# A change to a kernel

A Trainium2 kernel in raw Bass. Each change is traced through the code before it is run; then its result is given, and at the end why.

## The inputs

From the reference program:

~~~python
D_MODEL = 1024
BATCH = 1
SEQ = 2048
DEPTH = 2
D_MIX = D_MODEL
DN_HEADS = 4
DN_HEAD_K = 128
DN_HEAD_V = 128
DN_QK = DN_HEADS * DN_HEAD_K
DN_V = DN_HEADS * DN_HEAD_V
DN_CONV_DIM = 2 * DN_QK + DN_V
CONV_K = 5
DN_CHUNK = 64
N_DIR = 2
ATT_HEADS = 8
ATT_KV_HEADS = 2
ATT_HEAD_DIM = 64
ATT_Q = ATT_HEADS * ATT_HEAD_DIM
ATT_KV = ATT_KV_HEADS * ATT_HEAD_DIM
Q_BLOCK = 128
ROPE_THETA = 10000.0
GRID_W = 64
EPS = 1e-6
IN_SIZES = (DN_CONV_DIM, DN_V, N_DIR * DN_HEADS, N_DIR * DN_HEADS, ATT_Q, ATT_KV, ATT_KV, ATT_Q)
IN_COLS = sum(IN_SIZES)
kernel_name = "hybrid_deltanet_gqa_axial_encoder"
_drawn_inputs = setup_inputs
def setup_inputs(seed: int = 0) -> dict:
    key = jax.random.key(seed)
    ks = jax.random.split(key, 12)
    f32 = jnp.float32
    x = jax.random.normal(ks[0], (BATCH, SEQ, D_MODEL), f32)
    norm_w = 1.0 + 0.02 * jax.random.normal(ks[1], (DEPTH, D_MODEL), f32)
    w_in = jax.random.normal(ks[2], (DEPTH, D_MODEL, IN_COLS), f32) * D_MODEL ** -0.5
    conv_w = jax.random.normal(ks[3], (DEPTH, CONV_K, DN_CONV_DIM), f32) * CONV_K ** -0.5
    a_log = jnp.log(jax.random.uniform(ks[4], (DEPTH, N_DIR, DN_HEADS), f32, 1.0, 16.0))
    dt = jnp.exp(jax.random.uniform(ks[5], (DEPTH, N_DIR, DN_HEADS), f32, np.log(1e-3), np.log(1e-1)))
    dt_bias = dt + jnp.log(-jnp.expm1(-dt))
    dn_norm_w = 1.0 + 0.02 * jax.random.normal(ks[6], (DEPTH, DN_HEAD_V), f32)
    q_norm_w = 1.0 + 0.02 * jax.random.normal(ks[7], (DEPTH, ATT_HEAD_DIM), f32)
    k_norm_w = 1.0 + 0.02 * jax.random.normal(ks[8], (DEPTH, ATT_HEAD_DIM), f32)
    w_out = jax.random.normal(ks[9], (DEPTH, D_MIX, D_MODEL), f32) * D_MIX ** -0.5
    final_norm_w = 1.0 + 0.02 * jax.random.normal(ks[10], (D_MODEL,), f32)
    return {"x": x, "norm_w": norm_w, "w_in": w_in, "conv_w": conv_w, "a_log": a_log,
            "dt_bias": dt_bias, "dn_norm_w": dn_norm_w, "q_norm_w": q_norm_w, "k_norm_w": k_norm_w,
            "w_out": w_out, "final_norm_w": final_norm_w}
def setup_inputs(seed=0):
    import zlib
    import numpy as np
    out = dict(_drawn_inputs(seed))
    spreads = {}
    factors = {'norm_w': 3.069,
     'dn_norm_w': 4.839,
     'q_norm_w': 8.0,
     'k_norm_w': 8.0,
     'final_norm_w': 2.918}
    for name, (base, spread) in spreads.items():
        noise = np.random.default_rng([zlib.crc32(name.encode()), seed]).standard_normal(out[name].shape)
        drawn = base * np.exp(spread * noise) if base else spread * noise
        out[name] = __import__('jax').numpy.asarray(drawn.astype(out[name].dtype))
    for name, factor in factors.items():
        out[name] = (out[name] * factor).astype(out[name].dtype)
    return out
~~~

## The kernel

This version passes the check below. Parts that the changes do not touch are left out, as marked.

~~~python
from contextlib import ExitStack, contextmanager
import numpy as np
import concourse.bass as bass
from concourse import mybir
P = 128
F32 = mybir.dt.float32
F32R = mybir.dt.float32r
ALU = mybir.AluOpType
ACT = mybir.ActivationFunctionType
AX = mybir.AxisListType
SEQ = 2048
D_MODEL = 1024
DEPTH = 2
KT = D_MODEL // P
NC = SEQ // P
QB = 512
NQ = SEQ // QB
HALF = SEQ // 2
CONV_K = 5
PADW = SEQ + CONV_K - 1
EPS = 1e-6
DN_HEADS = 4
N_DIR = 2
ITEMS = N_DIR * DN_HEADS
# ... lines 25 to 27 left out
DH = 64
SCALE = float(DH) ** -0.5
BLK = 32
N_BLK = P // BLK
M_PAST, M_OFF, M_INCL = range(3)
CONV_TILES = 3 * DN_HEADS
T_V, T_Q, T_K = 0, DN_HEADS, 2 * DN_HEADS
T_AQ = CONV_TILES
T_AK = T_AQ + ATT_HEADS // 2
T_AV = T_AK + 1
T_Z = T_AV + 1
N_TILES = T_Z + 8
WCOLS = KT * P + 8
STATS = T_Z - T_Q
QUARTER = P // 4
# ... lines 43 to 48 stand in the diff
FIRST_BESIDE = (0, 2, 5, 8, 10, 12)
def rope_unit(n):
    pair, quarter = n % PAIR_TILES, n // PAIR_TILES
    return pair, quarter * QB
def unit_stores(n):
    return sum(16 * (8 if rope_unit(m)[0] == PAIR_TILES - 1 else 4) for m in range(n % 2, n + 1, 2))
W_BA = 2 * ITEMS
# ... lines 56 to 64 left out
class Buffers:
    def __init__(self, nc, stack, phase):
        self.nc, self.stack, self.phase = nc, stack, phase
    def sbuf(self, name, shape, dtype=F32):
        return self.stack.enter_context(self.nc.sbuf_tensor(f"{self.phase}_sb_{name}", shape, dtype))
    def banks(self):
        return self.stack.enter_context(self.nc.psum_tensor(f"{self.phase}_banks", [P, 8, QB], F32))
# ... lines 72 to 74 left out
def load_input(nc, a, c):
    names = "squared summed stored " + " ".join(f"x_loaded{k}" for k in range(KT))
    with ExitStack() as stack, semaphores(nc, names) as s:
        b = Buffers(nc, stack, "load")
        x = b.sbuf("x", [P, KT, SEQ])
        sq = b.sbuf("sq", [P, 2, SEQ])
        acc = c.sq_acc
        with nc.Block() as block:
# ... lines 83 to 98 left out
            def _(dve):
                nc.vector.memset(acc[:], 0.0).then_inc(s["summed"], 1)
                for k in range(KT):
                    dve.wait_ge(s["squared"], k + 1)
                    dve.wait_ge(s["summed"], k + 1)
                    nc.vector.tensor_tensor(acc[:], acc[:], sq[:, k % 2, :], ALU.add).then_inc(s["summed"], 1)
def diagonals(inv, n):
    return inv[:, n * NC // NQ:(n + 1) * NC // NQ].unsqueeze(2).broadcast_to([P, NC // NQ, P])
def input_projection(nc, a, c, l):
# ... lines 108 to 114 stand in the diff
        h_hi = b.sbuf("h_hi", [P, KT, SEQ], F32R)
        h_lo = b.sbuf("h_lo", [P, KT, SEQ], F32R)
        pad = b.sbuf("pad", [P, 2, PADW])
        out = b.sbuf("out", [P, 2, SEQ])
        w_raw = b.sbuf("w_raw", [P, 2, WCOLS])
# ... lines 120 to 125 stand in the diff
        ba_w = b.sbuf("ba_w", [P, KT, 2 * W_BA], F32R)
        qk_w = b.sbuf("qk_w", [P, 6])
        x_table = b.sbuf("x_table", [P, NC])
        x_inv = b.sbuf("x_inv", [P, NC])
        small = c.sq_acc
        ps = b.banks()
        pads = pad[:].rearrange("p u n -> p (u n)")
        ab = [pads[:, u * 2 * QB:(u + 1) * 2 * QB].rearrange("p (f t) -> p f t", f=2) for u in range(2)]
        xx = [pads[:, (2 + u) * 2 * QB:(3 + u) * 2 * QB].rearrange("p (f t) -> p f t", f=2) for u in range(2)]
# ... lines 135 to 146 stand in the diff
            @block.sync
            def _(sp):
# ... lines 149 to 176 left out
                def load_unit(n):
                    if n >= ROPE_UNITS:
                        return
                    pair, at = rope_unit(n)
# ... lines 181 to 194 left out
                def store_unit(n):
                    pair, at = rope_unit(n)
                    u, cols = n % 2, slice(at, at + QB)
                    for src, low in ((yy[u], 0), (xx[u], DH)):
                        sp.wait_ge(s["lo" if low else "hi"], n + 1)
                        for half in range(2):
                            rows = slice(low + half * QUARTER, low + (half + 1) * QUARTER)
                            if pair < PAIR_TILES - 1:
                                dst = a.att_q[PAIR_HEADS * pair:PAIR_HEADS * (pair + 1), rows, cols]
                                sp.dma_start(dst.rearrange("h r t -> r h t"), src[:, half, :]) \
                                    .then_inc(s[f"rope_stored{u}"], 16)
                            else:
                                for kv in range(KV_HEADS):
                                    sp.dma_start(a.att_k[kv, rows, cols], src[kv:P:PAIR_HEADS, half, :]) \
                                        .then_inc(s[f"rope_stored{u}"], 16)
                t = ROPE_TILE - 2
# ... lines 211 to 221 stand in the diff
                store_tile(ROPE_TILE - 1)
                for t in range(ROPE_TILE, N_TILES):
# ... lines 224 to 233 left out
            def _(pe):
                for t in range(NC):
                    mm = nc.tensor.matmul(ps[:, 4, t:t + 1], c.sq_acc[:, t * P:(t + 1) * P], c.ones[:, 0:1],
# ... lines 237 to 245 left out
                for k in range(KT):
                    pe.wait_ge(s["h_lo"], k + 1)
                    for part, h in enumerate((h_hi, h_lo)):
                        for n in range(NQ):
                            mm = nc.tensor.matmul(ps[0:2 * W_BA, 4 + n, :], ba_w[:, k, :],
# ... lines 251 to 254 left out
                    for w, h in ((w_hi, h_hi), (w_hi, h_lo), (w_lo, h_hi)):
                        for n in range(NQ):
                            mm = nc.tensor.matmul(ps[:, n, :], w[:, 0, k, :], h[:, k, n * QB:(n + 1) * QB],
                                                  start=(k == 0 and w is w_hi and h is h_hi), stop=(k == KT - 1 and w is w_lo))
                mm.then_inc(s["proj_done"], 2)
                def tile_half(i, u, half, sums=()):
                    t = i * 2 + u
                    pe.wait_ge(s["w_hi"], t + 1)
                    pe.wait_ge(s["w_lo"], t + 1)
                    pe.wait_ge(s["psum_free"], 2 * t + half + 1)
                    between = list(sums)
                    for k in range(KT):
                        for w, h in ((w_hi, h_hi), (w_hi, h_lo), (w_lo, h_hi)):
                            if between:
                                for extra in between.pop(0):
                                    extra()
                            for n in range(2):
                                at = half * HALF + n * QB
                                mm = nc.tensor.matmul(
# ... lines 274 to 288 stand in the diff
                    for u in range(2):
# ... lines 290 to 309 stand in the diff
                        for half in range(2):
                            tile_half(i, u, half)
# ... lines 312 to 323 stand in the diff
                nc.scalar.activation(x_table[:], ps[:, 4, 0:NC], ACT.Sqrt, bias=c.eps[:, 0:1],
                                     scale=1.0 / D_MODEL).then_inc(s["x_root"], 1)
                for n in range(NQ):
                    act.wait_ge(s["spread"], n + 1)
                    nc.scalar.copy(scale[:, n * QB:(n + 1) * QB], ps[:, n, :]).then_inc(s["scale_copied"], 1)
                act.wait_ge(s["small_loaded"], 32)
                nc.scalar.copy(ba_w[:, :, 0:W_BA], ba_raw[:]).then_inc(s["ba_hi"], 1)
# ... lines 331 to 348 left out
                act.sem_inc(s["psum_free"], 2)
                with act.Fori(0, CONV_TILES // 2) as i:
                    for u in range(2):
                        t = i * 2 + u
                        split_hi(t + 1, i + u, 1 - u)
                        for half in range(2):
                            lo = CONV_K // 2 + half * HALF
                            act.wait_ge(s["conv_done"], t + 1)
# ... lines 357 to 363 stand in the diff
                    act.wait_ge(s[f"out_stored{u}"], 16 * i + 16)
                    if squares:
                        act.wait_ge(s["squared"], t + 1)
# ... lines 367 to 382 stand in the diff
            @block.vector
            def _(dve):
                dve.wait_ge(s["x_root"], 1)
                nc.vector.reciprocal(x_inv[:], x_table[:]).then_inc(s["x_inv"], 1)
                dve.wait_ge(s["x_inv"], 1)
                for n in range(NQ):
                    nc.vector.tensor_tensor(scale[:, n * QB:(n + 1) * QB].rearrange("p (c t) -> p c t", t=P),
                                            c.ident[:].unsqueeze(1).broadcast_to([P, NC // NQ, P]), diagonals(x_inv, n),
# ... lines 391 to 424 left out
                with dve.Fori(0, CONV_TILES // 2) as i:
                    for u in range(2):
# ... lines 427 to 434 left out
                        for j in range(CONV_K):
# ... lines 436 to 439 left out
                            if j == 0:
                                nc.vector.tensor_scalar(out[:, u, :], src, taps[:, u, j:j + 1], None, ALU.mult).then_inc(done, 1)
                            else:
                                nc.vector.scalar_tensor_tensor(out=out[:, u, :], in0=src, scalar=taps[:, u, j:j + 1],
                                                               in1=out[:, u, :], op0=ALU.mult, op1=ALU.add).then_inc(done, 1)
# ... lines 445 to 467 stand in the diff
                    w_first, w_second, w_negative = 2 * k, 2 * k + 1, 4 + k
                    dve.wait_ge(s[f"ab_loaded{u}"], 16 * (n // 2 + 1))
                    dve.wait_ge(s["rope_loaded"], 16 * (n // PAIR_TILES + 1))
                    if n >= 2:
                        dve.wait_ge(s[f"rope_stored{u}"], unit_stores(n - 2))
                    for dst, half, src, weight, table in ((xx, 0, 0, w_first, 0), (yy, 0, 1, w_negative, 1),
                                                           (xx, 1, 1, w_second, 0), (yy, 1, 0, w_first, 1)):
                        op = nc.vector.scalar_tensor_tensor(out=dst[u][:, half, :], in0=ab[u][:, src, :],
# ... lines 476 to 478 left out
                def rope_rest(n):
# ... lines 480 to 482 left out
                    nc.vector.tensor_tensor(x, x, y, ALU.add).then_inc(s["added"], 1)
# ... lines 484 to 486 left out
                    nc.vector.tensor_tensor(x, x, factor, ALU.mult).then_inc(s["scaled"], 1)
                    dve.wait_ge(s["scaled"], n + 1)
                    nc.vector.tensor_copy(y.bitcast(F32R), x).then_inc(s["hi"], 1)
# ... lines 490 to 501 stand in the diff
                    for n in range(FIRST_BESIDE[t - ROPE_TILE], FIRST_BESIDE[t - ROPE_TILE] + UNITS_BESIDE[t - ROPE_TILE]):
                        rope_products(n)
# ... lines 504 to 515 stand in the diff
    a.dn_part = dram("dn_part", (NC, P, DN_HEADS, P))
    a.dn_o = dram("dn_o", (DN_HEADS, P, SEQ))
    a.att_o = dram("att_o", (ATT_HEADS, DH, SEQ))
# ... lines 519 to 529 stand in the diff
        low = b.sbuf("low", [P, NC, n_ba])
        beta = b.sbuf("beta", [P, NC, ITEMS])
        pos = b.sbuf("pos", [P, NC, ITEMS])
# ... lines 533 to 535 left out
        ln = b.sbuf("ln", [P, NC, ITEMS])
        inv = b.sbuf("inv", [P, NC, ITEMS])
        g = b.sbuf("g", [P, NC, ITEMS])
        rate = b.sbuf("rate", [P, ITEMS])
        kk = b.sbuf("kk", [P, DN_HEADS, NC])
        rk2 = b.sbuf("rk2", [P, DN_HEADS, NC])
        rows = b.sbuf("rows", [P, P])
        v = b.sbuf("v", [P, SEQ])
        vt = b.sbuf("vt", [P, NC, P])
        ps = b.banks()
        with nc.Block() as block:
# ... lines 547 to 552 stand in the diff
                    sp.dma_start(v[kv * DH:(kv + 1) * DH], a.proj[T_AK + kv].rearrange("(r c) t -> r c t", c=PAIR_HEADS)[:, KV_HEADS:]) \
                        .then_inc(s["v_loaded"], 16)
                sp.wait_ge(s["copied"], 1)
                sp.dma_start(a.b_rows.rearrange("c i t -> (c i) t"), rows[:]).then_inc(s["stored"], 16)
                sp.wait_ge(s["stored"], 16)
                sp.wait_ge(s["v_copied"], NQ)
                sp.dma_start(a.att_v.rearrange("p c k d -> p c (k d)"), vt[:]).then_inc(s["v_stored"], 16)
# ... lines 560 to 570 stand in the diff
                        at = (n * NQ + m) * P
                        mm = nc.tensor.transpose(ps[:, NQ + n, m * P:(m + 1) * P], v[:, at:at + P], c.ident[:])
                    mm.then_inc(s["v_turned"], 1)
                pe.wait_ge(s["dve_step"], 11)
                for d in range(N_DIR):
                    h = slice(d * DN_HEADS, (d + 1) * DN_HEADS)
                    nc.tensor.matmul(ps[:, 1 + d, 0:NC * DN_HEADS], masks[:, d, :], g[:, :, h], start=True, stop=True)
                nc.tensor.matmul(ps[:, 3, 0:NC * ITEMS], c.ones[:], g[:].rearrange("p c i -> p (c i)"),
                                 start=True, stop=True).then_inc(s["summed"], 1)
                pe.wait_ge(s["v_copied"], NQ)
                pe.wait_ge(s["dve_step"], 19)
                nc.tensor.transpose(ps[:, 7, 0:P], c.tok[:, T_BETA].rearrange("p c i -> p (c i)"), c.ident[:]) \
# ... lines 583 to 589 stand in the diff
                act.wait_ge(s["dve_step"], 5)
                nc.scalar.activation(e[:], mag[:], ACT.Exp, scale=-1.0).then_inc(s["act_step"], 1)
                for n in range(NQ):
                    act.wait_ge(s["v_turned"], n + 1)
                    nc.scalar.copy(vt[:, n * NQ:(n + 1) * NQ, :].rearrange("p c d -> p (c d)"), ps[:, NQ + n, :]) \
                        .then_inc(s["v_copied"], 1)
                act.wait_ge(s["dve_step"], 6)
# ... lines 597 to 604 left out
            def _(dve):
                step = s["dve_step"]
                dve.wait_ge(s["ba_turned"], 1)
                parts = ps[:, 0, :].rearrange("p (c w) -> p c w", w=2 * W_BA)
                nc.vector.tensor_copy(low[:], parts[:, :, W_BA:2 * W_BA]).then_inc(step, 1)
                dve.wait_ge(step, 1)
                nc.vector.tensor_tensor(x[:], parts[:, :, 0:W_BA], low[:], ALU.add).then_inc(step, 1)
                dve.wait_ge(step, 2)
                bias = decay[:, 1, :].unsqueeze(1).broadcast_to([P, NC, ITEMS])
                nc.vector.tensor_tensor(u[:], x[:, :, ITEMS:n_ba], bias, ALU.add).then_inc(step, 1)
                dve.wait_ge(step, 3)
                nc.vector.tensor_scalar(pos[:], u[:], 0.0, None, ALU.max).then_inc(step, 1)
                nc.vector.scalar_tensor_tensor(out=mag[:], in0=u[:], scalar=-1.0, in1=u[:], op0=ALU.mult,
                                               op1=ALU.max).then_inc(step, 1)
                dve.wait_ge(s["act_step"], 3)
                dve.wait_ge(step, 5)
                nc.vector.tensor_scalar(u[:], e[:], 1.0, None, ALU.add).then_inc(step, 1)
                dve.wait_ge(step, 6)
                nc.vector.scalar_tensor_tensor(out=g[:], in0=u[:], scalar=-1.0, in1=e[:], op0=ALU.add,
                                               op1=ALU.subtract).then_inc(step, 1)
                nc.vector.reciprocal(inv[:], u[:]).then_inc(step, 1)
                dve.wait_ge(step, 8)
                nc.vector.tensor_tensor(g[:], g[:], inv[:], ALU.mult).then_inc(step, 1)
                dve.wait_ge(step, 9)
                dve.wait_ge(s["act_step"], 4)
                nc.vector.tensor_tensor(ln[:], ln[:], g[:], ALU.subtract).then_inc(s["g_copied"], 1)
                dve.wait_ge(s["g_copied"], 1)
                nc.vector.scalar_tensor_tensor(out=ln[:], in0=ln[:], scalar=1.0, in1=pos[:], op0=ALU.mult,
                                               op1=ALU.add).then_inc(step, 1)
                dve.wait_ge(step, 10)
# ... lines 635 to 645 stand in the diff
                dve.wait_ge(step, 16)
                nc.vector.reciprocal(inv[:], beta[:]).then_inc(step, 1)
                dve.wait_ge(step, 17)
                for d in range(N_DIR):
                    h = slice(d * DN_HEADS, (d + 1) * DN_HEADS)
                    nc.vector.tensor_tensor(c.tok[:, T_BETA, :, h], inv[:, :, h], rk2[:].rearrange("p h c -> p c h"),
                                            ALU.mult).then_inc(step, 1)
# ... lines 653 to 659 left out
                nc.vector.tensor_copy(c.tok[:, T_LOG], g[:]).then_inc(s["g_copied"], 1)
                nc.vector.tensor_tensor(pos[:], mag[:], e[:], ALU.subtract).then_inc(s["g_copied"], 1)
                dve.wait_ge(s["turned"], 1)
                nc.vector.tensor_copy(rows[:], ps[:, 7, 0:P]).then_inc(s["copied"], 1)
# ... lines 664 to 667 left out
CHUNK_ORDER = [n // 2 if n % 2 == 0 else NC - 1 - n // 2 for n in range(NC)]
GROUP_STEPS = [(0, 2), (2, 6), (6, 10), (10, 14), (14, 16)]
# ... lines 670 to 689 left out
class Lanes:
# ... lines 691 to 696 left out
    def raw(self, g):
# ... lines 698 to 708 left out
    def column(self, g, n):
        col, wide = BLK - 1 - n, n + 1
# ... lines 711 to 714 left out
def delta_net(nc, a, c, l):
# ... lines 716 to 721 left out
    with ExitStack() as stack, semaphores(nc, names) as s:
        b = Buffers(nc, stack, "dn")
        pair = lambda name: b.sbuf(name, [P, N_DIR, DN_HEADS, P])
        masks = b.sbuf("masks", [P, N_DIR, 3, P])
# ... lines 726 to 737 left out
        r, se, oa, sq, ot, z, o, first_o, btc, y, am, kk = (room[:, n] for n in range(12))
# ... lines 739 to 743 left out
        ps = b.banks()
        bank = lambda n: ps[:, n, :].rearrange("p (h t) -> p h t", h=DN_HEADS)
        mask = lambda side, kind: masks[:, side, kind, :].unsqueeze(1).broadcast_to([P, DN_HEADS, P])
        heads = lambda side: range(side * DN_HEADS, (side + 1) * DN_HEADS)
        inverse, chain, outer, turned = (lambda side: bank(side)), (lambda side: bank(2 + side)), \
            (lambda side: bank(4 + side)), (lambda side: bank(6 + side))
        with nc.Block() as block:
            @block.sync
            def _(sp):
                def load_kqv(n):
                    if n >= 3:
                        sp.wait_ge(s["vt"], n - 2)
                    at = CHUNK_ORDER[n] * P
                    sp.dma_start(kqv[:, n % 3], a.proj[0:3 * DN_HEADS, :, at:at + P].rearrange("f p t -> p f t")) \
                        .then_inc(s[f"kqv_loaded{n % 3}"], 16)
                def store_blocks(n):
                    third = sum(n >= ready for ready in GROUP_READY)
                    sp.wait_ge(s["w"], n + 1)
                    for k in range(N_BLK):
                        at = slice(k * BLK, (k + 1) * BLK)
                        sp.dma_start(a.w_blk[CHUNK_ORDER[n], :, k].rearrange("h s t -> s h t"), w[at, CHUNK_ORDER[n], :, at]) \
                            .then_inc(s[f"w_stored{third}"], 16)
                def load_lanes(g):
                    first, last = GROUP_STEPS[g]
# ... lines 768 to 779 left out
                def load_beta(g):
                    first, last = GROUP_STEPS[g]
# ... lines 782 to 1120 left out
                        nc.gpsimd.tensor_tensor(tmp, factors, row, ALU.mult).then_inc(s["part"], 1)
                        pool.wait_ge(s["part"], done + 1)
                        nc.gpsimd.tensor_tensor(above, above, tmp, ALU.subtract).then_inc(s["part"], 1)
# ... lines 1124 to 1137 left out
                    nc.gpsimd.tensor_tensor(sq[:, side], o[:, side], o[:, side], ALU.mult).then_inc(s["squared"], 1)
# ... lines 1139 to 1197 left out
                        nc.vector.tensor_tensor(tmp, factors, row, ALU.mult).then_inc(s["part"], 1)
                        dve.wait_ge(s["part"], done + 1)
                        nc.vector.tensor_tensor(above, above, tmp, ALU.subtract).then_inc(s["part"], 1)
# ... lines 1201 to 1249 left out
                    nc.vector.tensor_reduce(mean[:, side, :], sq[:, side], AX.X, ALU.add).then_inc(s["summed"], 1)
# ... lines 1251 to 1333 left out
SLOTS = 4
# ... lines 1335 to 1350 left out
        quarter = b.sbuf("quarter", [NQ, NQ, P])
# ... lines 1352 to 1356 left out
        part = b.sbuf("part", [P, NQ, NQ])
        top = b.sbuf("top", [P, NQ])
        o = b.sbuf("o", [DH + 1, 2, QB])
        ps = b.banks()
# ... lines 1361 to 1439 left out
                    nc.tensor.transpose(ps[0:NQ, 6 + slot % 2, 0:P], top[:], c.ident[:]).then_inc(s["turned"], 1)
# ... lines 1441 to 1585 left out
def output_projection(nc, a, c, l):
# ... lines 1587 to 1589 left out
    with ExitStack() as stack, semaphores(nc, names) as s:
# ... lines 1591 to 1596 left out
        more = b.sbuf("x", [P, SEQ])
# ... lines 1598 to 1600 left out
        ps = b.banks()
# ... lines 1602 to 1604 left out
        sq = more[:]
        with nc.Block() as block:
# ... lines 1607 to 1649 left out
            def _(pe):
# ... lines 1651 to 1662 left out
                with pe.Fori(1, KT // 2) as i:
                    for u in range(2):
                        t = i * 2 + u
                        pe.wait_ge(s["w_lo"], t + 1)
                        for half in range(2):
                            pe.wait_ge(s["psum_free"], 2 * t + half + 1)
                            for k in range(KT):
                                for term, (w, y) in enumerate(((w_hi, y_hi[:, k, :]), (w_hi, y_lo[k]), (w_lo, y_hi[:, k, :]))):
                                    for n in range(2):
                                        at = half * HALF + n * QB
                                        mm = nc.tensor.matmul(
# ... lines 1674 to 1746 left out
                        nc.vector.tensor_tensor(acc[:], acc[:], sq, ALU.add).then_inc(s["summed"], 1)
def finish(nc, a, c):
    names = ("const_loaded x_sums x_root x_inv diagonal spread scale_copied normed stored "
             + " ".join(f"x_loaded{k}" for k in range(KT)))
    with ExitStack() as stack, semaphores(nc, names) as s:
# ... lines 1752 to 1757 left out
        ps = b.banks()
        with nc.Block() as block:
# ... lines 1760 to 1766 left out
            def _(pe):
                for t in range(NC):
                    mm = nc.tensor.matmul(ps[:, 4, t:t + 1], c.sq_acc[:, t * P:(t + 1) * P], c.ones[:, 0:1],
# ... lines 1770 to 1791 left out
            def _(act):
                act.wait_ge(s["x_sums"], 1)
                nc.scalar.activation(x_table[:], ps[:, 4, 0:NC], ACT.Sqrt, bias=c.eps[:, 0:1],
                                     scale=1.0 / D_MODEL).then_inc(s["x_root"], 1)
# ... lines 1796 to 1804 left out
FIRST_DIMS = [*range(0, DH // 4), *range(DH // 2, 3 * DH // 4)]
SECOND_DIMS = [d + DH // 4 for d in FIRST_DIMS]
def constants():
    f = np.float32
    i = np.arange(P)
    j, t = i[:, None], i[None, :]
    masks = np.zeros((P, N_DIR, 3, P), f)
    masks[:, 0, M_PAST] = j > t
    masks[:, 1, M_PAST] = j < t
    masks[:, 0, M_OFF] = j // BLK > t // BLK
# ... lines 1815 to 1822 stand in the diff
    ang = np.zeros((P, SEQ), f)
    for p in range(P):
        d = FIRST_DIMS[p // PAIR_HEADS]
        pos = (tok // DH if d < half else tok % DH).astype(f)
        ang[p] = pos * inv[d % (half // 2)]
    cos = np.cos(ang.astype(np.float64)).astype(f)
# ... lines 1829 to 1835 stand in the diff
    dram = lambda n, shape, dt=F32: nc.dram_tensor(n, shape, dt, kind="Internal").ap()
    a.x_res = dram("x_res", (KT, P, SEQ))
    a.ba = dram("ba", (2 * W_BA, SEQ))
    a.proj = dram("proj", (N_TILES, P, SEQ))
    scratch(a, dram)
    with ExitStack() as stack:
        sb = lambda n, shape: stack.enter_context(nc.sbuf_tensor(n, shape, F32))
# ... lines 1843 to 1853 stand in the diff
                @block.sync
# ... lines 1855 to 1865 stand in the diff
            token_inputs(nc, a, c, l)
            delta_net(nc, a, c, l)
            with ExitStack() as inner:
                c.delta = inner.enter_context(nc.sbuf_tensor("ahead_delta", [P, DN_HEADS, SEQ], F32))
                c.gates = inner.enter_context(nc.sbuf_tensor("ahead_gates", [P, DN_HEADS, SEQ], F32R))
                c.w_out = inner.enter_context(nc.sbuf_tensor("ahead_w", [P, 2, KT * P], F32))
                attention(nc, a, c, l)
# ... lines 1873 to 1879 stand in the diff
    w = np.asarray(w_in)
    conv = DN_HEADS * P
# ... lines 1882 to 1908 left out
    for v in (np.asarray(q_norm_w), np.asarray(k_norm_w)):
        first, second = np.repeat(v[:, FIRST_DIMS], PAIR_HEADS, axis=1), np.repeat(v[:, SECOND_DIMS], PAIR_HEADS, axis=1)
# ... lines 1911 to 1931 left out
~~~

## The check

Each version is built for the chip and then run in the instruction-level simulator with its race detector on. The run must end, and the outputs must be finite and agree with the reference within bounds. A version can fail by a data race, a semaphore race, a deadlock, NaN or inf, wrong values, a read of memory that it has not written, or a refusal by the build. The simulator fills memory that was never written with NaN and refuses most reads of bytes that still belong to an earlier tile. The race detector takes semaphore waits and drains, with what follows from them, as order. Queue order serves between TensorE's matmuls and transposes, except in the row-tile case below; on another engine it does not order a compute instruction's write after an earlier compute instruction's read, whatever the distance. It also counts as data races, when nothing orders them, two engines on one PSUM bank and 32-partition quadrant, reads included; two matmuls from different row tiles of one tiling mode into one bank and quadrant; and two Pool instructions in which different Q7 cores both read or both write the same 16 partitions, the cores being counted from each operand's start partition. A wait on an engine's compute instruction covers its earlier compute instructions. Most reads of SBUF or PSUM bytes last written under another tensor's name are refused, padding included.

## Change 1, to the kernel above

~~~diff
--- before.py
+++ after.py
@@ -43,6 +43,8 @@
 PAIR_TILES = 3
 PAIR_HEADS = 4
 N_ROWS = PAIR_HEADS * PAIR_TILES
+ROW_PARTS = 8
+SUM_ROWS = 32
 ROPE_UNITS = PAIR_TILES * NQ
 ROPE_TILE = T_Z + 2
 UNITS_BESIDE = (2, 3, 3, 2, 2, 0)
@@ -108,7 +110,7 @@
     names = ("x_loaded0 x_loaded1 x_loaded2 x_loaded3 x_sums x_root x_inv diagonal spread scale_copied small_loaded normed h_hi h_lo w_loaded0 w_loaded1 w_hi w_lo "
              "proj_done psum_free passed "
              "conv_step taps_kept conv_done out_ready out_stored0 out_stored1 ba_hi ba_split ba_stored edges "
-             "squared stats_done summed root inv_rms turned rows_copied rows_stored qk_w_loaded rope_loaded "
+             "squared squares_high squares_split stats_done rows_copied sums_stored rows_spread root inv_rms rows_stored qk_w_loaded rope_loaded "
              "ab_loaded0 ab_loaded1 inv_loaded0 inv_loaded1 products added scaled hi lo rope_stored0 rope_stored1")
     with ExitStack() as stack, semaphores(nc, names) as s:
         b = Buffers(nc, stack, "proj")
@@ -120,6 +122,8 @@
         w_hi = b.sbuf("w_hi", [P, 2, KT, P], F32R)
         w_lo = b.sbuf("w_lo", [P, 2, KT, P], F32R)
         nw = b.sbuf("nw", [P, KT])
+        with nc.sbuf_tensor("proj_sb_high_squares", [P, SEQ], F32R) as high:
+            pass
         sq = b.sbuf("sq", [P, SEQ])
         taps = b.sbuf("taps", [P, 2, WCOLS - KT * P])
         ba_raw = b.sbuf("ba_raw", [P, KT, W_BA])
@@ -135,12 +139,10 @@
         yy = [sq[:, u * 2 * QB:(u + 1) * 2 * QB].rearrange("p (f t) -> p f t", f=2) for u in range(2)]
         inv = [small[:, u * QB:(u + 1) * QB] for u in range(2)]
         rope = small[:, 2 * QB:4 * QB].rearrange("p (f t) -> p f t", f=2)
-        stats = lambda at, n: small[:, 2 * QB + at:2 * QB + at + n]
-        first_sums = stats(0, PAIR_TILES * NC * 4).rearrange("p (m c r) -> p m c r", m=PAIR_TILES, r=4)
-        rms = stats(PAIR_TILES * NC * 4, PAIR_TILES * NC * 4).rearrange("p (m r c) -> p m r c", m=PAIR_TILES, r=4)
-        rms_flat = stats(PAIR_TILES * NC * 4, PAIR_TILES * NC * 4)
-        row_table = stats(2 * PAIR_TILES * NC * 4, 2 * P).rearrange("p (f t) -> p f t", f=2)
-        sums = ps[:, 4:6, :].rearrange("p b n -> p (b n)")
+        raw, low = small[:], c.low_squares[:]
+        rms = sq[0:N_ROWS * ROW_PARTS, 0:SEQ // ROW_PARTS]
+        sums = ps[0:SUM_ROWS, 4:4 + NQ, :]
+        all_sums = ps[0:N_ROWS + 2 * DN_HEADS, 4:4 + NQ, :].rearrange("p b n -> p (b n)")
         scale = out[:, 1, :]
         xs = [pad[:, 0, 0:SEQ], pad[:, 1, 0:SEQ], out[:, 0, :], sq[:]]
         with nc.Block() as block:
@@ -211,11 +213,13 @@
                 load_weights(t)
                 store_tile(t)
                 load_weights(t + 1)
-                sp.wait_ge(s["rows_copied"], 2)
-                rows_out = a.qk_rows.rearrange("r (c p) -> (r c) p", p=P)
-                sp.dma_start(rows_out[0:P], row_table[:, 0, :]).then_inc(s["rows_stored"], 16)
-                sp.dma_start(rows_out[P:N_ROWS * NC], row_table[0:N_ROWS * NC - P, 1, :]).then_inc(s["rows_stored"], 16)
-                sp.wait_ge(s["rows_stored"], 32)
+                sp.wait_ge(s["rows_copied"], 1)
+                sp.dma_start(rms, small[0:N_ROWS, :].rearrange("r (c t) -> r c t", c=ROW_PARTS)).then_inc(s["rows_spread"], 16)
+                sp.dma_start(a.dn_sums, small[N_ROWS:N_ROWS + 2 * DN_HEADS, :]).then_inc(s["sums_stored"], 16)
+                sp.wait_ge(s["inv_rms"], 1)
+                sp.dma_start(a.qk_rows.rearrange("r (c t) -> (r c) t", c=ROW_PARTS), rms).then_inc(s["rows_stored"], 16)
+                sp.wait_ge(s["rows_stored"], 16)
+                sp.wait_ge(s["sums_stored"], 16)
                 load_rope(0)
                 load_unit(0)
                 load_unit(1)
@@ -274,15 +278,19 @@
                                     ps[:, 2 * half + n, :], w[:, u, k, :], h[:, k, at:at + QB],
                                     start=(k == 0 and w is w_hi and h is h_hi), stop=(k == KT - 1 and w is w_lo))
                     mm.then_inc(s["proj_done"], 1)
-                def square_sum(i, u, n):
+                def square_sum(i, u, n, first=False, last=False):
                     t = i * 2 + u
                     if n == 0:
-                        pe.wait_ge(s["squared"], t + 3)
-                    col = (t - T_Q) * 4 * NC + 4 * n
-                    mm = nc.tensor.matmul(sums[:, bass.ds(col, 4)], sq[:, n * P:(n + 1) * P], c.quarters[:],
-                                          start=True, stop=True)
-                    if n == NC - 1:
+                        pe.wait_ge(s["squares_split"], t + 1)
+                    col = (t - T_Q) * SUM_ROWS
+                    part, quarter = (high, low)[n // NQ], n % NQ
+                    mm = nc.tensor.matmul(sums[:, quarter, :], c.rows[:, col:col + SUM_ROWS],
+                                          part[:, quarter * QB:(quarter + 1) * QB],
+                                          start=first and n < NQ, stop=last and n >= NQ)
+                    if n == 2 * NQ - 1:
                         mm.then_inc(s["stats_done"], 1)
+                def square_sums(i, u, slots, **ends):
+                    return [[]] * slots + [[lambda n=n: square_sum(i, u, n, **ends)] for n in range(2 * NQ)]
                 for half in range(2):
                     tile_half(0, 1, half)
                 with pe.Fori(1, T_Q // 2 + 1) as i:
@@ -290,20 +298,18 @@
                         for half in range(2):
                             tile_half(i, u, half)
                 pe.wait_ge(s["out_ready"], 1)
-                with pe.Fori(T_Q // 2 + 1, T_Z // 2) as i:
+                i = T_Q // 2 + 1
+                for u in range(2):
+                    tile_half(i, u, 0)
+                    tile_half(i, u, 1, square_sums(i - 1, u, 12, first=u == 0))
+                for i in range(T_Q // 2 + 2, T_Z // 2):
                     for u in range(2):
                         tile_half(i, u, 0)
-                        tile_half(i, u, 1, [[lambda n=n: square_sum(i - 1, u, n)] for n in range(NC)])
+                        tile_half(i, u, 1, square_sums(i - 1, u, 12))
                 i = T_Z // 2
-                tile_half(i, 0, 0, [[lambda n=n: square_sum(i - 1, 0, n)] for n in range(NC)])
-                late = [[]] * 12 + [[lambda n=n: square_sum(i - 1, 1, n)] for n in range(8)]
-                late += [[lambda n=n: square_sum(i - 1, 1, n), lambda n=n: square_sum(i - 1, 1, n + 1)] for n in range(8, NC, 2)]
-                tile_half(i, 0, 1, late)
-                tile_half(i, 1, 0)
-                pe.wait_ge(s["inv_rms"], 1)
-                nc.tensor.transpose(ps[:, 6, 0:P], rms_flat[:, 0:P], c.ident[:])
-                nc.tensor.transpose(ps[0:N_ROWS * NC - P, 7, 0:P], rms_flat[:, P:N_ROWS * NC], c.ident[:]) \
-                    .then_inc(s["turned"], 1)
+                tile_half(i, 0, 0)
+                tile_half(i, 0, 1, square_sums(i - 1, 0, 0))
+                tile_half(i, 1, 0, square_sums(i - 1, 1, 8, last=True))
                 tile_half(i, 1, 1)
                 with pe.Fori(T_Z // 2 + 1, N_TILES // 2) as i:
                     for u in range(2):
@@ -312,12 +318,19 @@
             @block.gpsimd
             def _(pool):
                 pool.sem_inc(s["squared"], T_Q + 2)
+                pool.sem_inc(s["squares_high"], T_Q)
+                pool.sem_inc(s["squares_split"], T_Q)
+                pool.sem_inc(s["stats_done"], T_Q)
                 with pool.Fori(T_Q // 2, T_Z // 2) as i:
                     for u in range(2):
                         t = i * 2 + u
                         pool.wait_ge(s["out_ready"], t + 2)
-                        pool.wait_ge(s["stats_done"], t - T_Q)
-                        nc.gpsimd.tensor_tensor(sq[:], out[:, u, :], out[:, u, :], ALU.mult).then_inc(s["squared"], 1)
+                        pool.wait_ge(s["stats_done"], t)
+                        nc.gpsimd.tensor_tensor(high[:], out[:, u, :], out[:, u, :], ALU.mult).then_inc(s["squares_high"], 1)
+                        nc.gpsimd.tensor_tensor(raw, out[:, u, :], out[:, u, :], ALU.mult).then_inc(s["squared"], 1)
+                        pool.wait_ge(s["squares_high"], t + 1)
+                        pool.wait_ge(s["squared"], t + 3)
+                        nc.gpsimd.tensor_tensor(low, raw, high[:].bitcast(F32), ALU.subtract).then_inc(s["squares_split"], 1)
             @block.scalar
             def _(act):
                 act.wait_ge(s["x_sums"], 1)
@@ -357,7 +370,11 @@
                             evacuate(t, u, half, pad[:, u, lo:lo + HALF], ACT.Copy).then_inc(s["psum_free"], 1)
                         act.wait_ge(s["conv_done"], t + 3)
                         nc.scalar.activation(out[:, u, :], out[:, u, :], ACT.Silu).then_inc(s["out_ready"], 1)
-                def plain(i, u, func, more, squares=False):
+                def root_rms():
+                    act.wait_ge(s["rows_spread"], 16)
+                    nc.scalar.activation(rms, rms, ACT.Sqrt, bias=c.eps[0:N_ROWS * ROW_PARTS, 0:1], scale=1.0 / DH) \
+                        .then_inc(s["root"], 1)
+                def plain(i, u, func, more, squares=False, between=None):
                     t = i * 2 + u
                     if more:
                         split_hi(t + 1, i + u, 1 - u)
@@ -367,16 +384,17 @@
                     for half in range(2):
                         e = evacuate(t, u, half, out[:, u, half * HALF:(half + 1) * HALF], func)
                         e.then_inc(s["psum_free"], 1)
+                        if between and half == 0:
+                            between()
                     act.wait_ge(s["psum_free"], 2 * t + 4)
                     act.sem_inc(s["out_ready"], 1)
                 with act.Fori(T_AQ // 2, T_Z // 2) as i:
                     for u in range(2):
                         plain(i, u, ACT.Copy, True, True)
                 plain(T_Z // 2, 0, ACT.Silu, True, True)
-                act.wait_ge(s["summed"], 2)
-                nc.scalar.activation(rms.rearrange("p m r c -> p m c r"), first_sums, ACT.Sqrt, bias=c.eps[:, 0:1],
-                                     scale=1.0 / DH).then_inc(s["root"], 1)
-                plain(T_Z // 2, 1, ACT.Silu, True, True)
+                act.wait_ge(s["stats_done"], T_Z)
+                nc.scalar.copy(small[0:N_ROWS + 2 * DN_HEADS, :], all_sums).then_inc(s["rows_copied"], 1)
+                plain(T_Z // 2, 1, ACT.Silu, True, True, root_rms)
                 for t in range(ROPE_TILE, N_TILES):
                     plain(t // 2, t % 2, ACT.Silu, t + 1 < N_TILES)
                     act.dma_start(a.proj[t], out[:, t % 2, :]).then_inc(s[f"out_stored{t % 2}"], 16)
@@ -445,23 +463,6 @@
                 with dve.Fori(CONV_TILES // 2, T_Z // 2) as i:
                     for u in range(2):
                         split_w(i * 2 + u + 1, 1 - u)
-                def inverse_rms():
-                    att_sums = sums[:, (T_AQ - T_Q) * 4 * NC:STATS * 4 * NC] \
-                        .rearrange("p (m f c r) -> p m f c r", m=PAIR_TILES, f=2, r=4)
-                    dve.wait_ge(s["stats_done"], STATS)
-                    nc.vector.tensor_copy(first_sums, att_sums[:, :, 0]).then_inc(s["summed"], 1)
-                    dve.wait_ge(s["summed"], 1)
-                    nc.vector.tensor_tensor(first_sums, att_sums[:, :, 1], first_sums, ALU.add).then_inc(s["summed"], 1)
-                    nc.vector.tensor_reduce(c.sums[:].rearrange("p t c -> p (t c)"),
-                                            sums[:, 0:2 * DN_HEADS * 4 * NC].rearrange("p (n r) -> p n r", r=4),
-                                            AX.X, ALU.add).then_inc(s["edges"], 1)
-                    dve.wait_ge(s["root"], 1)
-                    nc.vector.reciprocal(rms_flat, rms_flat).then_inc(s["inv_rms"], 1)
-                def copy_rows():
-                    dve.wait_ge(s["turned"], 1)
-                    nc.vector.tensor_copy(row_table[:, 0, :], ps[:, 6, 0:P]).then_inc(s["rows_copied"], 1)
-                    nc.vector.tensor_copy(row_table[0:N_ROWS * NC - P, 1, :], ps[0:N_ROWS * NC - P, 7, 0:P]) \
-                        .then_inc(s["rows_copied"], 1)
                 def rope_products(n):
                     pair = rope_unit(n)[0]
                     u, k = n % 2, int(pair == PAIR_TILES - 1)
@@ -490,12 +491,12 @@
                     dve.wait_ge(s["hi"], n + 1)
                     nc.vector.tensor_tensor(x.bitcast(F32R), x, y, ALU.subtract).then_inc(s["lo"], 1)
                 split_w(T_Z + 1, 1)
-                inverse_rms()
                 split_w(T_Z + 2, 0)
-                copy_rows()
+                dve.wait_ge(s["root"], 1)
+                nc.vector.reciprocal(rms, rms).then_inc(s["inv_rms"], 1)
                 dve.wait_ge(s["qk_w_loaded"], 16)
                 nc.vector.tensor_scalar(qk_w[:, 4:6], qk_w[:, 1:4:2], -1.0, None, ALU.mult).then_inc(s["edges"], 1)
-                dve.wait_ge(s["edges"], 4)
+                dve.wait_ge(s["edges"], 3)
                 for t in range(ROPE_TILE, N_TILES):
                     if t + 1 < N_TILES:
                         split_w(t + 1, (t + 1) % 2)
@@ -504,12 +505,14 @@
                         rope_rest(n)
 TABLES = 5
 T_LOG, T_BETA, T_END, T_CHUNK, T_NEG_EG = range(TABLES)
+SUMS_AT = 256
 DN_D = P
 def scratch(a, dram):
     a.b_rows = dram("b_rows", (NC, ITEMS, P))
     a.w_blk = dram("w_blk", (NC, DN_HEADS, N_BLK, BLK, BLK))
     a.d_blk = dram("d_blk", (2, NC, N_DIR, DN_HEADS, N_BLK, BLK, BLK))
     a.qk_rows = dram("qk_rows", (N_ROWS, SEQ))
+    a.dn_sums = dram("dn_sums", (2 * DN_HEADS, SEQ))
     a.att_q = dram("att_q", (ATT_HEADS, P, SEQ))
     a.att_k = dram("att_k", (KV_HEADS, P, SEQ))
     a.att_v = dram("att_v", (P, NC, KV_HEADS, DH))
@@ -519,11 +522,12 @@
     a.att_den = dram("att_den", (ATT_HEADS, SEQ))
     a.den_rows = dram("den_rows", (ATT_HEADS, SEQ))
 def token_inputs(nc, a, c, l):
-    names = "loaded ba_turned act_step dve_step summed g_copied turned copied stored v_loaded v_turned v_copied v_stored"
+    names = "loaded ba_turned sums_turned act_step dve_step summed g_copied turned copied stored v_loaded v_turned v_copied v_stored"
     n_ba = 2 * ITEMS
     with ExitStack() as stack, semaphores(nc, names) as s:
         b = Buffers(nc, stack, "tab")
         ba = b.sbuf("ba", [2 * W_BA, SEQ])
+        square_sums = b.sbuf("square_sums", [2 * DN_HEADS, SEQ])
         masks = b.sbuf("masks", [P, N_DIR, P])
         decay = b.sbuf("decay", [P, 2, ITEMS])
         x = b.sbuf("x", [P, NC, n_ba])
@@ -547,6 +551,7 @@
             @block.sync
             def _(sp):
                 sp.dma_start(ba[:], a.ba).then_inc(s["loaded"], 16)
+                sp.dma_start(square_sums[:], a.dn_sums).then_inc(s["loaded"], 16)
                 sp.dma_start(masks[:], a.masks[:, :, M_INCL, :]).then_inc(s["loaded"], 16)
                 sp.dma_start(decay[:], a.decay[l].partition_broadcast(P)).then_inc(s["loaded"], 16)
                 for kv in range(KV_HEADS):
@@ -560,11 +565,15 @@
                 sp.wait_ge(s["v_stored"], 16)
             @block.tensor
             def _(pe):
-                pe.wait_ge(s["loaded"], 48)
+                pe.wait_ge(s["loaded"], 64)
                 for n in range(NC):
                     mm = nc.tensor.transpose(ps[:, 0, n * 2 * W_BA:(n + 1) * 2 * W_BA], ba[:, n * P:(n + 1) * P],
                                              c.ident[0:2 * W_BA, 0:2 * W_BA])
                 mm.then_inc(s["ba_turned"], 1)
+                for n in range(NC):
+                    mm = nc.tensor.transpose(ps[:, 2, SUMS_AT + n * 2 * DN_HEADS:SUMS_AT + (n + 1) * 2 * DN_HEADS],
+                                             square_sums[:, n * P:(n + 1) * P], c.ident[0:2 * DN_HEADS, 0:2 * DN_HEADS])
+                mm.then_inc(s["sums_turned"], 1)
                 pe.wait_ge(s["v_loaded"], 32)
                 for n in range(NQ):
                     for m in range(NQ):
@@ -583,7 +592,7 @@
                     .then_inc(s["turned"], 1)
             @block.scalar
             def _(act):
-                act.wait_ge(s["loaded"], 48)
+                act.wait_ge(s["loaded"], 64)
                 nc.scalar.activation(rate[:], decay[:, 0, :], ACT.Exp).then_inc(s["act_step"], 1)
                 act.wait_ge(s["dve_step"], 2)
                 nc.scalar.activation(beta[:], x[:, :, 0:ITEMS], ACT.Exp, scale=-1.0).then_inc(s["act_step"], 1)
@@ -635,11 +644,12 @@
                 nc.vector.scalar_tensor_tensor(out=g[:], in0=ln[:], scalar=-1.0,
                                                in1=rate[:].unsqueeze(1).broadcast_to([P, NC, ITEMS]),
                                                op0=ALU.mult, op1=ALU.mult).then_inc(step, 1)
-                k0 = T_K - T_Q
-                nc.vector.tensor_scalar(kk[:], c.sums[:, k0:k0 + DN_HEADS, :], EPS, None, ALU.add).then_inc(step, 1)
+                token_sums = ps[:, 2, SUMS_AT:SUMS_AT + 2 * DN_HEADS * NC].rearrange("p (c f) -> p f c", f=2 * DN_HEADS)
+                dve.wait_ge(s["sums_turned"], 1)
+                nc.vector.tensor_scalar(kk[:], token_sums[:, DN_HEADS:2 * DN_HEADS], EPS, None, ALU.add).then_inc(step, 1)
                 dve.wait_ge(step, 12)
                 nc.vector.reciprocal(rk2[:], kk[:]).then_inc(step, 1)
-                nc.vector.tensor_scalar(c.q_eps[:], c.sums[:, 0:DN_HEADS, :], EPS, None, ALU.add).then_inc(step, 1)
+                nc.vector.tensor_scalar(c.q_eps[:], token_sums[:, 0:DN_HEADS], EPS, None, ALU.add).then_inc(step, 1)
                 dve.wait_ge(step, 14)
                 nc.vector.tensor_scalar(c.q_eps[:], c.q_eps[:], EPS * DN_D, None, ALU.mult).then_inc(step, 1)
                 nc.vector.tensor_scalar(beta[:], beta[:], 1.0, None, ALU.add).then_inc(step, 1)
@@ -1815,8 +1825,11 @@
     masks[:, 1, M_OFF] = j // BLK < t // BLK
     masks[:, 0, M_INCL] = j <= t
     masks[:, 1, M_INCL] = j >= t
-    ind = np.zeros((P, 4), f)
-    ind[i, i % PAIR_HEADS] = 1
+    rows = np.zeros((P, STATS, SUM_ROWS), f)
+    for tile in range(2 * DN_HEADS):
+        rows[:, tile, N_ROWS + tile] = 1
+    for tile in range(2 * DN_HEADS, STATS):
+        rows[i, tile, PAIR_HEADS * ((tile - 2 * DN_HEADS) // 2) + i % PAIR_HEADS] = 1
     half = DH // 2
     inv = (f(10000.0) ** (-np.arange(0, half, 2, dtype=f) / f(half))).astype(f)
     tok = np.arange(SEQ)
@@ -1829,7 +1842,7 @@
     sin = np.sin(ang.astype(np.float64)).astype(f)
     quarter = np.zeros((NQ, NQ, 1), f)
     quarter[np.arange(NQ), np.arange(NQ)] = -1
-    return {"masks": masks, "ident": np.eye(P, dtype=f), "ones": np.ones((P, P), f), "quarters": ind,
+    return {"masks": masks, "ident": np.eye(P, dtype=f), "ones": np.ones((P, P), f), "rows": rows.reshape(P, STATS * SUM_ROWS),
             "rope": np.stack([cos, sin]), "quarter": np.ascontiguousarray(np.broadcast_to(quarter, (NQ, NQ, P)))}
 def build(nc, a):
     c = Arrays()
@@ -1843,11 +1856,12 @@
         c.ident = sb("c_ident", [P, P])
         c.ones = sb("c_ones", [P, P])
         c.eps = sb("c_eps", [P, 2])
-        c.quarters = sb("c_quarters", [P, 4])
-        c.sums = sb("c_sums", [P, 2 * DN_HEADS, NC])
+        c.rows = stack.enter_context(nc.sbuf_tensor("c_rows", [P, STATS * SUM_ROWS], F32R))
         c.tok = sb("c_tok", [P, TABLES, NC, ITEMS])
         c.v_scale = sb("c_v_scale", [P, NC, DN_HEADS])
         c.q_eps = sb("c_q_eps", [P, DN_HEADS, NC])
+        with nc.sbuf_tensor("c_low_squares", [P, SEQ], F32R) as c.low_squares:
+            pass
         c.sq_acc = sb("c_sq_acc", [P, SEQ])
         with semaphores(nc, "loaded set_up") as s:
             with nc.Block() as block:
@@ -1855,11 +1869,13 @@
                 def _(sp):
                     sp.dma_start(c.ident[:], a.ident).then_inc(s["loaded"], 16)
                     sp.dma_start(c.ones[:], a.ones).then_inc(s["loaded"], 16)
-                    sp.dma_start(c.quarters[:], a.quarters).then_inc(s["loaded"], 16)
+                    sp.dma_start(c.sq_acc[:, 0:STATS * SUM_ROWS], a.rows).then_inc(s["loaded"], 16)
                     sp.wait_ge(s["loaded"], 48)
                 @block.vector
                 def _(dve):
                     nc.vector.memset(c.eps[:], EPS).then_inc(s["set_up"], 1)
+                    dve.wait_ge(s["loaded"], 48)
+                    nc.vector.tensor_copy(c.rows[:], c.sq_acc[:, 0:STATS * SUM_ROWS]).then_inc(s["set_up"], 1)
         load_input(nc, a, c)
         with nc.Fori(0, DEPTH) as l:
             input_projection(nc, a, c, l)
@@ -1873,7 +1889,7 @@
                 output_projection(nc, a, c, l)
         finish(nc, a, c)
 _SHAPES = ["x_in", "w_in", "w_ba", "norm_w", "decay", "dn_norm_w", "qk_norm_w", "w_out",
-           "masks", "ident", "ones", "quarters", "rope", "quarter"]
+           "masks", "ident", "ones", "rows", "rope", "quarter"]
 def lay_out(x, norm_w, w_in, conv_w, a_log, dt_bias, dn_norm_w, q_norm_w, k_norm_w, w_out, final_norm_w):
     depth = w_in.shape[0]
     g = {"x_in": np.asarray(x)[0].T.reshape(KT, P, SEQ)}
~~~

### Trace

1. Hunks in order.
- Constants `ROW_PARTS = 8`, `SUM_ROWS = 32`. New semaphores `squares_high squares_split sums_stored rows_spread`; `summed` and `turned` removed.
- `high` [P, SEQ] F32R is allocated and released at once, before `sq`.
- `raw` = `c.sq_acc`, `low` = `c.low_squares`, `rms` = `sq[0:96, 0:256]`, `sums` = `ps[0:32, 4:8]`, `all_sums` = `ps[0:20, 4:8]`.
- SP: SBUF-to-SBUF DMA from `small` to `rms`, stores to `dn_sums` and `qk_rows`.
- PE: `square_sum` becomes one accumulation group per bank 4 to 7; loops unrolled; two transposes removed.
- Pool: three instructions per tile, semaphores pre-incremented by T_Q.
- ACT: copy of `all_sums`, `root_rms`.
- DVE: `inverse_rms` and `copy_rows` removed, reciprocal on `rms`, `edges` wait 4 to 3.
- `token_inputs`: load of `dn_sums`, transposes into bank 2 from column 256, `loaded` 48 to 64.
- Constant `rows`, tensor `c.rows`, and `c.low_squares` released at once before `c.sq_acc`.

2. Numbers. T_Q = 4 and T_AQ = 12. The old view `att_sums` holds 3 pairs of 2 tiles, so T_Z = 18 and STATS = 14. ROPE_TILE = 20, and N_TILES = 26 agrees with the six entries of `UNITS_BESIDE`. N_ROWS = 12, so `rms` spans 96 partitions.

3. Placement of the released tensors. A tensor allocated with `with nc.sbuf_tensor(...)` is freed when the block exits, so the 8192 bytes per partition of `high` and of `c.low_squares` are unowned afterwards. The next allocation in each case has the same size: `sq` after `high`, `c.sq_acc` after `c.low_squares`. The placement is not printed. If the next tensor lands at the freed address, `high` covers `sq`, and `low` covers `raw`; space does not grow. The following steps test both pairs under the rule that most reads of bytes last written under another name are refused.

4. Pair `high` / `sq`. Who reads under which name?
- Early, `sq` serves as `xs[3]`, written and read as `sq`.
- Pool writes `high[:]`, then reads `high[:].bitcast(F32)`, the same tensor, after `squares_high >= t + 1`. At t = 4 the value goes from 4 to 5.
- PE reads `high` after `squares_split >= t + 1`.
- `rms` is written as `sq` by the DMA, in all 96 × 256 elements, then read as `sq` by ACT, DVE and SP.
- `yy` is the `dst` of `rope_products` before `rope_rest` reads it; lines 476 to 482 are left out.
Every printed read follows a write under its own name.

5. Pair `low` / `raw`. Pool writes `raw` (sq_acc), waits `squared >= t + 3` (6 to 7 at t = 4), reads `raw` and writes `low` in one instruction, which is an exact in-place update. PE reads `low`, last written as `low`. On the next trip `raw` is written before it is read.
- After t = 17 the bytes carry the name `c_low_squares`. ACT writes `small[0:20, :]`, and SP reads only rows 0 to 19.
- `inv` and `rope` are loaded by SP before DVE reads them (`rope_loaded` is printed; the `inv` lines are left out). They cover columns 0 to 2047.
- The first use of `acc` in `output_projection` is left out.
- At set-up the DMA writes `c.sq_acc[:, 0:448]`, and DVE copies it after `loaded >= 48`.
No printed read crosses names.

6. Pool write-after-read. Trip t waits `stats_done >= t`. The semaphore starts at 4 and PE adds 1 on n = 7 of each tile, so value t means the sums of tile t−1 have finished. At t = 5 that is tile 4; at t = 17 it is tile 16. Those matmuls waited on `squares_split >= t`, which orders Pool's earlier subtract too. The writes of `high` and `raw` therefore follow all reads. All Pool operands start at partition 0, so each core keeps its own 16 partitions.

7. Does the first Pool write to `raw` follow the earlier PE reads of `c.sq_acc` (x sums)? Pool waits `out_ready >= 6`, incremented by ACT, which began with `act.wait_ge(s["x_sums"], 1)`. That chain orders it. The early readers of `xs[3]` precede the projections that `out_ready` follows.

8. PE group. For i = 3, tiles 6 and 7 carry the sums of tiles 4 and 5, with `first` only at u = 0; `start` is set for n = 0 to 3, once per bank. The loop i = 4 to 8 covers tiles 6 to 15. Tile 18 half 1 carries tile 16, and tile 19 half 0 carries tile 17 with `last`. `between` has 24 pop points against lists of 20, 8 and 16 entries. The largest `col` is 13 × 32 = 416, ending at 448. Each output is 32 partitions × 512 columns, one bank. The Trainium skill, PSUM — Partial Sum Buffer, warns that a first matmul clears the bits of its whole bank and quadrants; the interleaved projections start only in banks 0 to 3. The earlier readers of banks 4 to 7 (the ba sums) are in omitted lines; PE's `out_ready >= 1` wait stands before the first start.

9. Deadlock? Sums of tile t need Pool, which needs `out_ready >= t + 2` (tile t evacuated). In `plain`, ACT's evacuation of tile t+2 needs `squared >= t + 3`, the `raw` write of tile t. Both Pool reads of `out` come at or before that instruction.
- Tile 17: Pool needs `stats_done >= 17`, given in tile 18 half 1. That half needs `squares_split >= 17` and `psum_free` from tile 17, neither of which depends on later work.
- Tile 19 half 0 needs `w_hi >= 20`, from `split_hi(19)` inside `plain(9, 0)`, and `psum_free >= 39`, from tile 18 half 0. Both come before ACT's wait on `stats_done >= 18`.
- SP issues `load_weights(19)` before waiting on `rows_copied`. ACT's `root_rms` comes after `split_hi(20)`, whose weights are issued before that wait if the passing DVE order held: `split_w(T_Z + 2, 0)` stood before `copy_rows`, so tile 20 was loaded earlier.
No cycle forms.

10. ACT copy. `stats_done >= 18` covers all PE writes to banks 4 to 7 and all reads of `high` and `low`. The source spans four banks, 2048 columns, inside the PSUM free limit. SP's write to `rms` follows `rows_copied`. The source view `r c t` keeps partitions in dim 0, and row r part c lands on partition 8r + c, which matches `(r c) t` in `qk_rows`. The loads of `rope` and `inv` follow `rows_stored` and `sums_stored`. DVE's writes to `yy` follow the `rope` load.

11. `edges`: the removed reduce gave one increment, so 4 becomes 3. The removed waits on `summed`, `turned` and `stats_done` have no users left in the printed lines of this phase.

12. `token_inputs`. Four loads give 64. The transposes fill columns 256 to 383 of bank 2. Does the masks matmul into bank 2 collide with DVE's reads of `token_sums`? PE waits `dve_step >= 11`, incremented by the `g` instruction (`mult`, `mult` with `rate`): steps 1 to 9 precede, the `ln` add gives 10, `g` gives 11. The reads of `token_sums` are steps 12 and 14, after it on DVE. The matmul `ps[:, 1 + d, 0:64]` with d = 1 writes bank 2 on all 128 partitions, ordered only after step 11. DVE's reads wait only on `sums_turned`, which precedes that matmul. No printed wait on `summed` stands between step 11 and step 12, and the matmul does not wait for step 14. The same PSUM page states that different columns of one bank and quadrant still collide. PE's write and DVE's read are unordered.

13. Weighing. The aliasing, the PE group and the semaphore counts close on printed lines. F32R operands written by Pool remain a possible build refusal that the printed lines cannot settle. The bank 2 pair in step 12 lacks an ordering on every schedule and is reached in the first layer. The forecast is a data race, a PSUM bank conflict between TensorE and VectorE in `token_inputs`.

Verdict before the run: it fails with a data race (chance of passing: 6 in 100).

### Result

The version failed with a data race.

~~~text
PsumBankConflict: PSUM bank conflict (core 0): PE WRITE(tab_banks) and the earlier DVE READ(tab_banks) both use PSUM bank 2, partitions 0-31, and nothing orders them: the earlier instruction is DVE instruction #245 and engine PE is only synchronized with DVE instructions through #244.
Prior Instruction I-3666 : DVE TensorScalarPtr wait:S[sums_turned]>=1 out=[dt.float32@tab_sb_kk_set:[[64, 128], [1, 64]]] in=[dt.float32@tab_banks_set+1284:[[4096, 128], [1, 4], [8, 16]], 0.000001] op0=AluOpType.add reverse0=False op1=AluOpType.bypass reverse1=False apply_transpose=False is_tensor_scalar_addr=False is_scalar_tensor_tensor=False is_tensor_tensor_scan=False negate_second_output=False  update:S[dve_step]++1
Current Instruction I-3610 :  PE Matmult out=[dt.float32@tab_banks_set+1024:[[4096, 128], [1, 64]]] in=[dt.float32@tab_sb_g_set+4:[[128, 128], [8, 16], [1, 4]], dt.float32@tab_sb_masks_set+128:[[256, 128], [1, 128]]] start_tensor_calc=True stop_tensor_calc=True tile_size=(128, 128) tile_position=(0, 0) 
~~~

## Trying a fix

Step 12 found it: DVE #245 is the `kk` read, `dve_step` 12; the PE write at byte 1024 is the d = 1 masks matmul, ordered only through #244, step 11. PE must also await the second `token_sums` reader, `q_eps`, step 14.

~~~diff
--- before.py
+++ after.py
@@ -581,5 +581,5 @@
                         mm = nc.tensor.transpose(ps[:, NQ + n, m * P:(m + 1) * P], v[:, at:at + P], c.ident[:])
                     mm.then_inc(s["v_turned"], 1)
-                pe.wait_ge(s["dve_step"], 11)
+                pe.wait_ge(s["dve_step"], 14)
                 for d in range(N_DIR):
                     h = slice(d * DN_HEADS, (d + 1) * DN_HEADS)
~~~

The wait at 14 covers `g`, `kk`, `rk2` and the first `q_eps`, so both DVE reads of bank 2 finish before the masks matmuls. DVE reaches 14 needing only `sums_turned`, which PE signals earlier, so no cycle forms. The next increments follow DVE's own wait for 14. What remains is a fault hidden behind this one: wrong values, or a refused read in a left-out part or the second layer. Chance of passing: 85 in 100.

The patched version passed the check.

The pass confirms that PE's wait for `dve_step` 14 orders both bank 2 reads before the masks matmuls; the patched version was not run on a chip. It cures the fault, giving up their overlap with `kk`, `rk2` and the first `q_eps`. "byte 1024" is an element offset. "needing only `sums_turned`" holds after step 11; earlier DVE also waits for `ba_turned` and `act_step`, which the old wait at 11 already needed, so the patch adds no cycle.

## Why change 1 failed

By the Trainium skill, PSUM — Partial Sum Buffer, two engines on one bank and quadrant collide even at disjoint columns. Before the change `kk` and `c.q_eps` read `c.sums` in SBUF, so the same matmuls and the wait at 11 were safe. By the same page, where the two overlap on a chip, they raise a collision error and the read mostly returns wrong data (not run).

The trace in hindsight. Step 12 decided it. Step 11 misstates one thing: `stats_done` keeps users in this phase, `pool.wait_ge(s["stats_done"], t)` and `act.wait_ge(s["stats_done"], T_Z)`, as steps 6 and 10 themselves use; only `summed` and `turned` lost theirs, and the forecast does not rest on it. Steps 3, 4, 5 and 8 rested on unprinted placement or left-out lines, and step 9 inferred the load of tile 20 from the earlier DVE order. The failing run reached `token_inputs`, so the build accepted Pool's F32R operands, and the first layer's `input_projection` raised no aliasing, race or deadlock fault in the simulator. The patched version leaves those lines unchanged and passes the whole check.

To carry over. When a change parks data in spare columns of a PSUM bank already in use, list every engine's access to that bank and quadrant and find an order between each pair from different engines, by a wait, a drain or what follows from them, since disjoint columns do not separate them. Count the existing step semaphore to see whether the new reads fall before or after the value the other engine waits for.
